# A change to a kernel

A Trainium2 kernel in Tile. Each change is traced through the code before it is run; then its result is given, and at the end why.

## The inputs

From the reference program:

~~~python
D_MODEL = 1024
BATCH = 1
SEQ = 512
DEPTH = 2
N_A_LAYERS = DEPTH // 2
N_B_LAYERS = DEPTH - N_A_LAYERS
D_FF = 256 * ((8 * D_MODEL // 3 + 255) // 256)
CONV_WIDTH = 3
HEAD_DIM = 64
N_HEADS = D_MODEL // (2 * HEAD_DIM)
Q_BLOCK = 128
EPS = 1e-6
LAMBDA_STD = 0.1
kernel_name = "yoco_shortconv_diffattn_macaron"
_drawn_inputs = setup_inputs
def setup_inputs(seed: int = 0) -> dict:
    key = jax.random.key(seed)
    ks = jax.random.split(key, 20)
    f32 = jnp.float32
    nrm = lambda k, shape, fan_in: jax.random.normal(k, shape, f32) * (fan_in ** -0.5)
    return {
        "x": jax.random.normal(ks[0], (BATCH, SEQ, D_MODEL), f32),
        "g_norm": 1.0 + 0.02 * jax.random.normal(ks[1], (DEPTH, 6, D_MODEL), f32),
        "w_ffn_gate": nrm(ks[2], (DEPTH, 2, D_MODEL, D_FF), D_MODEL),
        "w_ffn_up": nrm(ks[3], (DEPTH, 2, D_MODEL, D_FF), D_MODEL),
        "w_ffn_down": nrm(ks[4], (DEPTH, 2, D_FF, D_MODEL), D_FF),
        "w_conv_in": nrm(ks[5], (N_A_LAYERS, D_MODEL, 3 * D_MODEL), D_MODEL),
        "w_conv": nrm(ks[6], (N_A_LAYERS, CONV_WIDTH, D_MODEL), CONV_WIDTH),
        "w_conv_out": nrm(ks[7], (N_A_LAYERS, D_MODEL, D_MODEL), D_MODEL),
        "g_kv": 1.0 + 0.02 * jax.random.normal(ks[8], (D_MODEL,), f32),
        "w_kv": nrm(ks[9], (D_MODEL, 2 * D_MODEL), D_MODEL),
        "w_q": nrm(ks[10], (N_B_LAYERS, D_MODEL, D_MODEL), D_MODEL),
        "lambda_q1": LAMBDA_STD * jax.random.normal(ks[11], (N_B_LAYERS, HEAD_DIM), f32),
        "lambda_k1": LAMBDA_STD * jax.random.normal(ks[12], (N_B_LAYERS, HEAD_DIM), f32),
        "lambda_q2": LAMBDA_STD * jax.random.normal(ks[13], (N_B_LAYERS, HEAD_DIM), f32),
        "lambda_k2": LAMBDA_STD * jax.random.normal(ks[14], (N_B_LAYERS, HEAD_DIM), f32),
        "g_subln": 1.0 + 0.02 * jax.random.normal(ks[15], (N_B_LAYERS, 2 * HEAD_DIM), f32),
        "w_o": nrm(ks[16], (N_B_LAYERS, D_MODEL, D_MODEL), D_MODEL),
    }
def setup_inputs(seed=0):
    import zlib
    import numpy as np
    out = dict(_drawn_inputs(seed))
    spreads = {}
    factors = {'g_kv': 3.571, 'lambda_k2': 2.741, 'g_subln': 5.225}
    for name, (base, spread) in spreads.items():
        noise = np.random.default_rng([zlib.crc32(name.encode()), seed]).standard_normal(out[name].shape)
        drawn = base * np.exp(spread * noise) if base else spread * noise
        out[name] = __import__('jax').numpy.asarray(drawn.astype(out[name].dtype))
    for name, factor in factors.items():
        out[name] = (out[name] * factor).astype(out[name].dtype)
    return out
~~~

## The kernel

This version passes the check below.

~~~python
import math
from contextlib import ExitStack
import concourse.bass as bass
import concourse.tile as tile
from concourse import mybir
from concourse.masks import make_identity
from concourse._compat import with_exitstack
F32 = mybir.dt.float32
F32R = mybir.dt.float32r
BF16 = mybir.dt.bfloat16
AF = mybir.ActivationFunctionType
ALU = mybir.AluOpType
AX = mybir.AxisListType
PSUM = bass.MemoryType.PSUM
P = 128
D = 1024
S = 512
FF = 2816
NK = D // P
NF = FF // P
NH = 8
HD = 64
EPS = 1e-6
CHUNKS = [(0, 7), (7, 14), (14, 22)]
HALVES = [(0, 256), (256, 512)]
FULL = (0, 512)
HEAD_PAIRS = 3
TAIL = 4
POST_FIRST = 4
WUNITS = 7
TEMPS = 4
HALF_TEMPS = 10
RAW = 2
LAMBDA_INIT = 0.8 - 0.6 * math.exp(-0.3 * 1)
MASKED = -3.0e38
@with_exitstack
def yoco_kernel(ctx: ExitStack, tc, i, out):
    nc = tc.nc
    const = ctx.enter_context(tc.tile_pool(name="const", bufs=1))
    xpool = ctx.enter_context(tc.tile_pool(name="xpool", bufs=1))
    apool = ctx.enter_context(tc.tile_pool(name="apool", bufs=5 * NK))
    mpool = ctx.enter_context(tc.tile_pool(name="mpool", bufs=1))
    wraw = ctx.enter_context(tc.tile_pool(name="wraw", bufs=RAW))
    wsp = ctx.enter_context(tc.tile_pool(name="wsp", bufs=WUNITS))
    tpool = ctx.enter_context(tc.tile_pool(name="tpool", bufs=1))
    small = ctx.enter_context(tc.tile_pool(name="small", bufs=4))
    rpool = ctx.enter_context(tc.tile_pool(name="rpool", bufs=1))
    def slot(dtype, name):
        return apool.tile([P, S], dtype, tag="a", name=name)
    def parts_of(name):
        return slot(F32R, name + "_hi"), slot(F32R, name + "_lo")
    def large(dtype, name):
        return mpool.tile([P, 4, 2 + S], dtype, tag="l", name=name, bufs=2)
    def temp(n=S, name="t"):
        if n <= S // 2:
            return tpool.tile([P, S // 2], F32, tag="th", name=name, bufs=HALF_TEMPS)[:, :n]
        return tpool.tile([P, S], F32, tag="t", name=name, bufs=TEMPS)[:, :n]
    ps = ctx.enter_context(tc.tile_pool(name="ps", bufs=6, space=PSUM))
    pst = ctx.enter_context(tc.tile_pool(name="pst", bufs=2, space=PSUM))
    nc.scalar.preload_act_table_set("abs_reciprocal_sqrt_and_small")
    halves = {}
    for n in (D, 2 * HD):
        halves[n] = const.tile([P, P], F32, name=f"half{n}")
        nc.vector.memset(halves[n], -0.5 / n)
    eps = const.tile([P, 1], F32, name="eps")
    nc.vector.memset(eps, EPS)
    gn = const.tile([P, 12, NK], F32, name="gn")
    nc.scalar.dma_start(gn, i["gn"])
    gkv = const.tile([P, NK], F32, name="gkv")
    nc.scalar.dma_start(gkv, i["gkv"])
    wcv = const.tile([P, NK, 3], F32, name="wcv")
    nc.scalar.dma_start(wcv, i["wcv"])
    gsub = const.tile([P, 1], F32, name="gsub")
    nc.scalar.dma_start(gsub, i["gsub"])
    x = xpool.tile([P, NK, S], F32, name="x")
    for k in range(0, NK, 2):
        nc.sync.dma_start(x[:, k : k + 2, :256], i["x"][:, k : k + 2, :256])
    half_g = const.tile([P, 12, NK], F32, name="half_g")
    nc.vector.tensor_scalar_mul(half_g, gn, 0.5)
    def pair_of_units(name):
        hi = wsp.tile([P, 1024], F32R, tag="whi", name=name + "hi")
        lo = wsp.tile([P, 1024], F32R, tag="wlo", name=name + "lo")
        return hi, lo
    def unit(src, n):
        raw = wraw.tile([P, 1024], F32, tag="raw", name="raw")
        nc.sync.dma_start(raw[:, :n], src)
        hi, lo = pair_of_units("w")
        nc.scalar.copy(hi[:, :n], raw[:, :n])
        nc.vector.tensor_tensor(lo[:, :n], raw[:, :n], hi.bitcast(F32)[:, :n], op=ALU.subtract)
        return hi, lo
    def split(dst_hi, dst_lo, src, on_act=True):
        if on_act:
            nc.scalar.copy(dst_hi, src)
        else:
            nc.vector.tensor_copy(dst_hi, src)
        nc.vector.tensor_tensor(dst_lo, src, dst_hi.bitcast(F32), op=ALU.subtract)
    def products(acc, pairs, first=True, last=True):
        n = len(pairs)
        for j, (wh, wl, ah, al) in enumerate(pairs):
            nc.tensor.matmul(acc, wh, ah, start=first and j == 0, stop=False)
            nc.tensor.matmul(acc, wh, al, start=False, stop=False)
            nc.tensor.matmul(acc, wl, ah, start=False, stop=last and j == n - 1)
    def cols(u, k):
        return u[0][:, k * P : (k + 1) * P], u[1][:, k * P : (k + 1) * P]
    def sums(us, t):
        return [ps.tile([P, S], F32, tag="ps", name="acc")[:, : t[1] - t[0]] for _ in us]
    def projects(us, h, t, accs=None, ks=None, nk=None):
        accs = accs or sums(us, t)
        for k in ks or range(len(h)):
            hh, hl = h[k]
            for u, acc in zip(us, accs):
                pair = cols(u, k) + (hh[:, t[0] : t[1]], hl[:, t[0] : t[1]])
                products(acc, [pair], k == 0, k == (nk or len(h)) - 1)
        return accs
    def project(u, h, t):
        return projects([u], h, t)[0]
    def inv_rms(total, dst, n, by_log=False):
        y = temp(n, "n_y")
        if by_log:
            nc.scalar.activation(y, total, AF.Ln, bias=eps, scale=-2.0)
            nc.scalar.activation(y, y, AF.Exp, scale=-0.5)
        else:
            nc.scalar.activation(y, total, AF.Abs_reciprocal_sqrt, bias=eps, scale=-2.0)
        q = temp(n, "n_q")
        nc.scalar.square(q, y)
        nc.vector.scalar_tensor_tensor(q, total, -0.5 * EPS, q, op0=ALU.add, op1=ALU.mult)
        nc.vector.scalar_tensor_tensor(dst, q, 1.5, y, op0=ALU.add, op1=ALU.mult)
    def squares_of(accs, src, m):
        acc = accs[m % 2]
        if m < 2:
            nc.scalar.square(acc, src)
        else:
            sq = temp(src.shape[-1], "sq")
            nc.scalar.square(sq, src)
            nc.vector.tensor_tensor(acc, acc, sq, op=ALU.add)
    def total_of(accs, n):
        tot = pst.tile([P, S], F32, tag="st", name="tot")[:, :n]
        for j, acc in enumerate(accs):
            nc.tensor.matmul(tot, halves[D], acc, start=j == 0, stop=j == 1)
        return tot
    def new_h():
        return [parts_of("h") for _ in range(NK)]
    class Prenorm:
        def __init__(self, gi):
            self.gi, self.h = gi, new_h()
            self.r2 = rpool.tile([P, S], F32, tag="r2", name="r2")
        def hi(self, k, t):
            a, b = t
            nc.scalar.mul(self.h[k][0][:, a:b], x[:, k, a:b], gn[:, self.gi, k : k + 1])
        def lo(self, k, t):
            a, b = t
            hh, hl = self.h[k]
            nc.vector.scalar_tensor_tensor(
                hl[:, a:b],
                x[:, k, a:b],
                gn[:, self.gi, k : k + 1],
                hh.bitcast(F32)[:, a:b],
                op0=ALU.mult,
                op1=ALU.subtract,
            )
        def rest(self, t):
            a, b = t
            accs = [rpool.tile([P, S // 2], F32, tag=z, name=z) for z in ("xacc0", "xacc1")]
            for k in range(NK):
                squares_of(accs, x[:, k, a:b], k)
            inv_rms(total_of(accs, b - a), self.r2[:, a:b], b - a)
    class Store:
        def hi(self, k, t):
            a, b = t
            nc.sync.dma_start(out[:, k, a:b], x[:, k, a:b])
        def lo(self, k, t):
            pass
        def rest(self, t):
            pass
    def post(f, r1, c, t, after, ks=range(NK)):
        a, b = t
        for k in ks:
            d = temp(b - a, "d")
            nc.vector.scalar_tensor_tensor(d, f[k][:, a:b], c[:, k : k + 1], r1, op0=ALU.mult, op1=ALU.mult)
            nc.vector.tensor_tensor(x[:, k, a:b], x[:, k, a:b], d, op=ALU.add)
            after.hi(k, t)
            if k > 0:
                after.lo(k - 1, t)
        if k == NK - 1:
            after.lo(k, t)
    def run(steps):
        for _ in steps:
            pass
    def closing(groups, c, after, then, step=2):
        f = [slot(F32, "f") if p is None else p for p in groups.parts]
        faccs = [rpool.tile([P, S], F32, tag=z, name=z) for z in ("facc0", "facc1")]
        def finish(ms, t):
            a, b = t
            for m, acc in zip(ms, groups(ms, t)):
                if groups.parts[m] is None:
                    nc.scalar.copy(f[m][:, a:b], acc)
                else:
                    nc.vector.tensor_tensor(f[m][:, a:b], f[m][:, a:b], acc, op=ALU.add)
                squares_of([z[:, a:b] for z in faccs], f[m][:, a:b], m)
        def rms(t):
            a, b = t
            for m in range(NK - TAIL, NK):
                finish([m], t)
            r1 = temp(b - a, "r1")
            inv_rms(total_of([z[:, a:b] for z in faccs], b - a), r1, b - a)
            return r1
        for m in range(0, NK - TAIL, step):
            finish(range(m, m + step), FULL)
        one, two = HALVES
        post(f, rms(one), c, one, after)
        r1 = rms(two)
        ahead = then(one)
        next(ahead, None)
        after.rest(one)
        post(f, r1, c, two, after, range(POST_FIRST))
        next(ahead, None)
        post(f, r1, c, two, after, range(POST_FIRST, NK))
        run(ahead)
        after.rest(two)
        run(then(two))
    class Groups:
        def __init__(self, load, a, parts=None):
            self.load, self.a, self.units, self.begun = load, a, {}, ()
            self.parts = parts or [None] * NK
        def __call__(self, ms, t):
            for m in ms:
                if m not in self.units:
                    self.units[m] = self.load(m)
            us = [self.units[m] for m in ms]
            if self.begun and list(ms) == [0]:
                return projects(us, self.a, t, *self.begun)
            return projects(us, self.a, t)
        def begin(self, ks):
            if not self.begun:
                self.units[0] = self.load(0)
                self.begun = sums([0], FULL), None
            projects([self.units[0]], self.a, FULL, self.begun[0], ks, NK)
            self.begun = self.begun[0], range(ks[-1] + 1, NK)
    def ffn(l, s, h, pn, extra=None):
        r2 = pn.r2
        parts = [None] * NK
        load = lambda m: (unit(i["wg"][l, s, m], 1024), unit(i["wu"][l, s, m], 1024))
        us, act = [], []
        def gate(accs, t, a):
            p, q = t
            n = q - p
            g, up = accs
            gs = temp(n, "gs")
            nc.vector.tensor_tensor(gs, g, r2[:, p:q], op=ALU.mult)
            us = temp(n, "us")
            nc.vector.tensor_tensor(us, up, r2[:, p:q], op=ALU.mult)
            nc.scalar.activation(gs, gs, AF.Silu)
            nc.vector.tensor_tensor(us, us, gs, op=ALU.mult)
            split(a[0][:, p:q], a[1][:, p:q], us)
        def start():
            us.extend(load(m) for m in range(HEAD_PAIRS))
            act.extend(parts_of("act") for _ in range(HEAD_PAIRS))
        def head(t, first=False):
            if not us:
                start()
            if first:
                accs = [project(u, h, t) for m in range(2) for u in us[m]]
            else:
                accs = projects([*us[0], *us[1]], h, t)
            yield
            gate(accs[:2], t, act[0])
            gate(accs[2:], t, act[1])
            yield
            for m in range(2, HEAD_PAIRS):
                gate(projects(us[m], h, t), t, act[m])
        def body(after, then):
            for ci, (m0, m1) in enumerate(CHUNKS):
                a = act if ci == 0 else []
                for m in range(m0 + len(a), m1):
                    a.append(parts_of("act"))
                    gate(projects(load(m), h, FULL), FULL, a[-1])
                n = m1 - m0
                down = Groups(lambda m: unit(i["wd"][l, s, m][:, m0 * P : m1 * P], n * P), a, parts)
                if ci == 0 and extra is not None:
                    extra()
                if ci == len(CHUNKS) - 1:
                    closing(down, half_g[:, 6 * l + (1 if s == 0 else 5), :], after, then)
                    continue
                for m in range(NK):
                    (acc,) = down([m], FULL)
                    if parts[m] is None:
                        parts[m] = slot(F32, "f")
                        nc.scalar.copy(parts[m], acc)
                    else:
                        nc.vector.tensor_tensor(parts[m], parts[m], acc, op=ALU.add)
        head.start = start
        return head, body
    def conv(l, h, pn):
        r2 = pn.r2
        rr = rpool.tile([P, S], F32, tag="rr", name="rr")
        y, us, cus = [], [], []
        load = lambda m: [unit(i["wci"][j * NK + m], 1024) for j in (1, 2, 0)]
        def tile_of(m, t, accs):
            p, q = t
            n = q - p
            c, u, b = accs
            cs = temp(n, "cs")
            nc.scalar.copy(cs, c)
            if m == 0:
                nc.scalar.square(rr[:, p:q], r2[:, p:q])
            if p == 0:
                if m % 4 == 0:
                    z = large(F32, "cu")
                    nc.vector.memset(z[:, :, 0:2], 0.0)
                    cus.extend(z[:, k, :] for k in range(4))
                y.append(parts_of("y"))
            cu = cus[m]
            v = cu[:, 2 + p : 2 + q]
            nc.vector.tensor_tensor(v, u, cs, op=ALU.mult)
            nc.vector.tensor_tensor(v, v, rr[:, p:q], op=ALU.mult)
            z = temp(n, "z")
            nc.scalar.mul(z, v, wcv[:, m, 2:3])
            nc.vector.scalar_tensor_tensor(z, cu[:, 1 + p : 1 + q], wcv[:, m, 1:2], z, op0=ALU.mult, op1=ALU.add)
            nc.vector.scalar_tensor_tensor(z, cu[:, p:q], wcv[:, m, 0:1], z, op0=ALU.mult, op1=ALU.add)
            nc.vector.tensor_tensor(z, z, b, op=ALU.mult)
            nc.vector.tensor_tensor(z, z, r2[:, p:q], op=ALU.mult)
            split(y[m][0][:, p:q], y[m][1][:, p:q], z)
        def head(t):
            if t[0] == 0:
                us.extend(load(m) for m in range(2))
            accs = projects(us[0], h, t)
            yield
            tile_of(0, t, accs)
            yield
            tile_of(1, t, projects(us[1], h, t))
        def body(after, then):
            for m in range(2, NK):
                tile_of(m, FULL, projects(load(m), h, FULL))
            closing(Groups(lambda m: unit(i["wco"][m], 1024), y), gn[:, 6 * l + 3, :], after, then)
        return head, body
    def attention(l, h, pn, xkv):
        c = const
        ident = c.tile([P, P], F32, name="ident")
        make_identity(nc, ident)
        ident16 = c.tile([P, P], BF16, name="ident16")
        nc.vector.tensor_copy(ident16, ident)
        mask = c.tile([P, P], BF16, name="mask")
        nc.gpsimd.memset(mask, 0.0)
        nc.gpsimd.affine_select(
            out=mask, in_=mask, compare_op=ALU.is_ge, fill=MASKED, base=0, pattern=[[-1, P]], channel_multiplier=1
        )
        gs = c.tile([P, 1], F32, name="gs")
        nc.vector.tensor_scalar_mul(gs, gsub, 1.0 - LAMBDA_INIT)
        lam = temp(4 * HD, "lam")
        nc.scalar.dma_start(lam, i["lam"].broadcast_to([P, 4 * HD]))
        lprod = temp(2 * HD, "lprod")
        nc.vector.tensor_tensor(lprod, lam[:, : 2 * HD], lam[:, 2 * HD :], op=ALU.mult)
        lsum = c.tile([P, 2], F32, name="lsum")
        nc.vector.reduce_sum(lsum, lprod.rearrange("p (n d) -> p n d", d=HD), axis=AX.X)
        lexp = c.tile([P, 2], F32, name="lexp")
        nlam = c.tile([P, 1], F32, name="nlam")
        NB = S // P
        r2 = pn.r2
        us, qs = [], []
        def query(n, t, acc):
            a, b = t
            nc.vector.tensor_tensor(qs[n][:, a:b], acc, r2[:, a:b], op=ALU.mult)
        def head(t):
            if t[0] == 0:
                us.extend(unit(i["wq"][n], 1024) for n in range(4))
                qs.extend(slot(F32, "q") for _ in range(NH))
            accs = projects(us, h, t)
            yield
            for n, acc in enumerate(accs):
                query(n, t, acc)
        def body(after, then):
            table = tc.keep_in_program_order(nc.scalar.preload_act_table_set("natural_log_exp_and_others"))
            with tc.issue_after(table.ins):
                nc.scalar.activation(lexp, lsum, AF.Exp)
            nc.vector.tensor_tensor(nlam, lexp[:, 1:2], lexp[:, 0:1], op=ALU.subtract)
            nc.vector.tensor_scalar_add(nlam, nlam, -LAMBDA_INIT)
            hkv = new_h()
            for n in range(len(us), NH):
                query(n, FULL, project(unit(i["wq"][n], 1024), h, FULL))
                if n < NH - 1:
                    for k in range(3 * (n - 4), min(3 * (n - 3), NK)):
                        split(hkv[k][0], hkv[k][1], xkv[k])
            v = {}
            def values(half):
                accs = [ps.tile([P, S], F32, tag="ps", name="v_acc") for _ in range(NB)]
                for kk in range(NK // 2):
                    uh, ul = unit(i["wv"][half][:, kk * 1024 : (kk + 1) * 1024], 1024)
                    for j in range(2):
                        k = 2 * kk + j
                        for tt in range(NB):
                            ah, al = (z[:, tt * P : (tt + 1) * P] for z in hkv[k])
                            wh, wl = (z[:, j * S : (j + 1) * S] for z in (uh, ul))
                            nc.tensor.matmul(accs[tt], ah, wh, start=k == 0, stop=False)
                            nc.tensor.matmul(accs[tt], al, wh, start=False, stop=False)
                            nc.tensor.matmul(accs[tt], ah, wl, start=False, stop=k == NK - 1)
                for tt in range(NB):
                    v[half, tt] = parts_of("v")
                    split(*v[half, tt], accs[tt])
            kacc, ku, kq, aT, mixed, pv = {}, {}, {}, {}, {}, {}
            def keys(n, k0, k1):
                if k0 == 0:
                    kacc[n] = ps.tile([P, S], F32, tag="ps", name="k_acc")
                    ku[n] = unit(i["wk"][n], 1024)
                for k in range(k0, k1):
                    products(kacc[n], [cols(ku[n], k) + tuple(hkv[k])], k == 0, k == NK - 1)
                if k1 == NK:
                    split(kq[n][2], kq[n][3], kacc[n])
            def queries(n):
                hi, lo = pair_of_units("kq")
                kq[n] = [hi[:, :S], lo[:, :S], hi[:, S:], lo[:, S:]]
                split(kq[n][0], kq[n][1], qs[n])
            def scores(n, *qts):
                qh, ql, kh, kl = kq[n]
                nq = len(qts)
                top = small.tile([P, 2, nq], F32, tag="top", name="top")
                sc = []
                banks = [ps.tile([P, S], F32, tag="ps", name="sc") for _ in range(2)]
                at = 0
                for z, qt in enumerate(qts):
                    w = (qt + 1) * P
                    qq = slice(qt * P, w)
                    sc.append([bank[:, at : at + w] for bank in banks])
                    at += w
                    for j, (q, k) in enumerate(((qh, kh), (qh, kl), (ql, kh))):
                        for cc, s in enumerate(sc[z]):
                            r = slice(cc * HD, (cc + 1) * HD)
                            nc.tensor.matmul(s, q[r, qq], k[r, :w], start=j == 0, stop=False)
                    for cc, s in enumerate(sc[z]):
                        nc.tensor.matmul(s[:, qt * P :], ident16, mask, start=False, stop=True)
                        nc.vector.tensor_reduce(top[:, cc, z : z + 1], s, axis=AX.X, op=ALU.max)
                neg = small.tile([P, 2, nq], F32, tag="neg", name="neg")
                nc.vector.tensor_scalar_mul(neg, top, -(HD**-0.5))
                sums = small.tile([P, 2, nq], F32, tag="sums", name="sums")
                inv = small.tile([P, 2, nq], F32, tag="inv", name="inv")
                pe = {}
                for z, qt in enumerate(qts):
                    for cc in range(2):
                        pe[cc, z] = temp((qt + 1) * P, "e")
                        nc.scalar.activation(
                            pe[cc, z],
                            sc[z][cc],
                            AF.Exp,
                            bias=neg[:, cc, z : z + 1],
                            scale=HD**-0.5,
                            accum_out=sums[:, cc, z : z + 1],
                        )
                nc.vector.reciprocal(inv, sums)
                nl = small.tile([P, nq], F32, tag="nl", name="nl")
                nc.vector.tensor_scalar_mul(nl, inv[:, 1, :], nlam)
                for z, qt in enumerate(qts):
                    p, m = pe[0, z], pe[1, z]
                    nc.scalar.mul(m, m, nl[:, z : z + 1])
                    nc.vector.scalar_tensor_tensor(p, p, inv[:, 0, z : z + 1], m, op0=ALU.mult, op1=ALU.add)
                    mixed[n, qt] = p
            def block(z, j, qt):
                return z[:, (3 * j + qt) * P : (3 * j + NB) * P]
            def turn(n, qt):
                if qt == NB - 1:
                    aT[n] = [large(F32R, z).rearrange("p a b -> p (a b)")[:, : 13 * P] for z in ("aT_hi", "aT_lo")]
                tr = pst.tile([P, NB, P], F32, tag="st", name="tr")
                for j in range(qt + 1):
                    nc.tensor.transpose(tr[:, j, :], mixed[n, qt][:, j * P : (j + 1) * P], ident)
                dst = [z.rearrange("p (j s) -> p j s", s=P)[:, qt : 4 * qt + 1 : 3, :] for z in aT[n]]
                split(*dst, tr[:, : qt + 1, :])
            def attend(n):
                oacc = ps.tile([P, S], F32, tag="ps", name="oacc")
                e0 = (n % 4) * P
                for j in range(NB):
                    vh, vl = (z[:, e0 : e0 + P] for z in v[n // 4, j])
                    ah, al = (block(z, j, j) for z in aT[n])
                    q = slice(j * P, S)
                    nc.tensor.matmul(oacc[:, q], vh, ah, start=j == 0, stop=False)
                    nc.tensor.matmul(oacc[:, q], vh, al, start=False, stop=False)
                    nc.tensor.matmul(oacc[:, q], vl, ah, start=False, stop=j == NB - 1)
                nc.scalar.copy(qs[n], oacc)
                pv[n] = temp(S, "osq")
                nc.scalar.square(pv[n], qs[n])
            def sub_norm(n):
                tot = pst.tile([P, S], F32, tag="st", name="otot")
                nc.tensor.matmul(tot, halves[2 * HD], pv[n], start=True, stop=True)
                ro = temp(S, "ro")
                inv_rms(tot, ro, S, by_log=True)
                nc.vector.scalar_tensor_tensor(qs[n], qs[n], gs, ro, op0=ALU.mult, op1=ALU.mult)
            on = []
            wo = Groups(lambda m: unit(i["wo"][m], 1024), on)
            def normed(*ns):
                for n in ns:
                    on.append(parts_of("on"))
                    split(*on[n], qs[n])
            values(0)
            queries(0)
            keys(0, 0, NK)
            values(1)
            scores(0, 3)
            for n in range(NH):
                more = n < NH - 1
                scores(n, 2)
                if more:
                    queries(n + 1)
                    keys(n + 1, 0, 4)
                else:
                    normed(4, 5)
                    wo.begin(range(0, 4))
                if n > 0:
                    attend(n - 1)
                turn(n, 3)
                if more:
                    keys(n + 1, 4, NK)
                else:
                    wo.begin(range(4, 6))
                scores(n, 1, 0)
                if n > 0:
                    sub_norm(n - 1)
                if n == 5:
                    normed(0, 1, 2, 3)
                turn(n, 2)
                if more:
                    scores(n + 1, 3)
                turn(n, 1)
                turn(n, 0)
            normed(6)
            attend(NH - 1)
            sub_norm(NH - 1)
            normed(7)
            closing(wo, gn[:, 6 * l + 3, :], after, then, step=1)
        return head, body
    xkv = []
    def keep():
        for _ in range(2):
            z = large(F32, "xkv")
            xkv.extend(z[:, k, :S] for k in range(4))
        for k in range(NK):
            nc.vector.scalar_tensor_tensor(xkv[k], x[:, k, :], gkv[:, k : k + 1], pn.r2, op0=ALU.mult, op1=ALU.mult)
    subs = [
        lambda p: ffn(0, 0, p.h, p),
        lambda p: conv(0, p.h, p),
        lambda p: ffn(0, 1, p.h, p),
        lambda p: ffn(1, 0, p.h, p, keep),
        lambda p: attention(1, p.h, p, xkv),
        lambda p: ffn(1, 1, p.h, p),
    ]
    pn = Prenorm(0)
    head, body = subs[0](pn)
    head.start()
    for k in range(0, NK, 4):
        nc.sync.dma_start(x[:, k : k + 4, 256:], i["x"][:, k : k + 4, 256:])
    for t in HALVES:
        for k in range(NK):
            pn.hi(k, t)
            pn.lo(k, t)
        pn.rest(t)
        run(head(t, t[0] == 0))
    for j in range(1, len(subs)):
        nxt = Prenorm(2 * j)
        head, next_body = subs[j](nxt)
        body(nxt, head)
        body, pn = next_body, nxt
    body(Store(), lambda t: iter(()))
def _tiles(w):
    k, m = w.shape
    return w.reshape(k // P, P, m // P, P).transpose(2, 1, 0, 3).reshape(m // P, P, k)
def _cols(v):
    import numpy as np
    return np.moveaxis(v.reshape(*v.shape[:-1], NK, P), -1, 0)
def kernel(**inputs):
    import numpy as np
    import concourse.bacc as bacc
    from concourse.bass_utils import run_bass_kernel_spmd
    a = {k: np.asarray(v) for k, v in inputs.items()}
    stack = lambda w: np.stack([np.stack([_tiles(z) for z in y]) for y in w])
    w_kv = a["w_kv"]
    arrays = {
        "x": a["x"].reshape(S, NK, P).transpose(2, 1, 0),
        "gn": _cols(a["g_norm"].reshape(12, D)),
        "gkv": _cols(a["g_kv"]),
        "wg": stack(a["w_ffn_gate"]),
        "wu": stack(a["w_ffn_up"]),
        "wd": stack(a["w_ffn_down"]),
        "wci": _tiles(a["w_conv_in"][0]),
        "wcv": np.moveaxis(_cols(a["w_conv"][0]), 1, 2),
        "wco": _tiles(a["w_conv_out"][0]),
        "wk": _tiles(w_kv[:, :D]),
        "wv": w_kv[:, D:].reshape(NK, P, 2, S).transpose(2, 1, 0, 3).reshape(2, P, NK * S),
        "wq": _tiles(a["w_q"][0]),
        "wo": _tiles(a["w_o"][0]),
        "lam": np.stack([a[n][0] for n in ("lambda_q1", "lambda_q2", "lambda_k1", "lambda_k2")]).reshape(1, 4 * HD),
        "gsub": a["g_subln"].reshape(P, 1),
    }
    arrays = {f"in_{k}": np.ascontiguousarray(v) for k, v in arrays.items()}
    nc = bacc.Bacc("TRN2", target_bir_lowering=False, num_devices=1)
    aps = {
        k[3:]: nc.dram_tensor(k, v.shape, mybir.dt.from_np(v.dtype), kind="ExternalInput").ap()
        for k, v in arrays.items()
    }
    out = nc.dram_tensor("out_x", (P, NK, S), F32, kind="ExternalOutput").ap()
    with tile.TileContext(nc) as tc:
        yoco_kernel(tc, aps, out)
    r = run_bass_kernel_spmd(nc, [arrays], core_ids=[0])
    y = np.asarray(r.results[0]["out_x"])
    return np.ascontiguousarray(y.transpose(2, 1, 0)).reshape(1, S, D)
~~~

## The check

Each version is built for the chip and then run in the instruction-level simulator with its race detector on. The run must end, and the outputs must be finite and agree with the reference within bounds. A version can fail by a data race, a semaphore race, a deadlock, NaN or inf, wrong values, a read of memory that it has not written, or a refusal by the build. The simulator fills memory that was never written with NaN and refuses most reads of bytes that still belong to an earlier tile. Tile gives a tile its slot at its first write; tiles of one tag take their slots in the order in which the code first writes them, while other ready work may be reordered; a deadlock over slots is found when the kernel is built.

## Change 1, to the kernel above

~~~diff
--- before.py
+++ after.py
@@ -22,6 +22,7 @@
 HD = 64
 EPS = 1e-6
 CHUNKS = [(0, 7), (7, 14), (14, 22)]
+LAST_CHUNKS = [(0, 8), (8, 16), (16, 22)]
 HALVES = [(0, 256), (256, 512)]
 FULL = (0, 512)
 HEAD_PAIRS = 3
@@ -73,20 +74,24 @@
     gsub = const.tile([P, 1], F32, name="gsub")
     nc.scalar.dma_start(gsub, i["gsub"])
     x = xpool.tile([P, NK, S], F32, name="x")
-    for k in range(0, NK, 2):
-        nc.sync.dma_start(x[:, k : k + 2, :256], i["x"][:, k : k + 2, :256])
+    def load_x(k, n, t):
+        nc.sync.dma_start(x[:, k : k + n, t[0] : t[1]], i["x"][:, k : k + n, t[0] : t[1]])
     half_g = const.tile([P, 12, NK], F32, name="half_g")
     nc.vector.tensor_scalar_mul(half_g, gn, 0.5)
     def pair_of_units(name):
         hi = wsp.tile([P, 1024], F32R, tag="whi", name=name + "hi")
         lo = wsp.tile([P, 1024], F32R, tag="wlo", name=name + "lo")
         return hi, lo
-    def unit(src, n):
+    def unit(src, n, pieces=1, between=lambda: None):
         raw = wraw.tile([P, 1024], F32, tag="raw", name="raw")
-        nc.sync.dma_start(raw[:, :n], src)
         hi, lo = pair_of_units("w")
-        nc.scalar.copy(hi[:, :n], raw[:, :n])
-        nc.vector.tensor_tensor(lo[:, :n], raw[:, :n], hi.bitcast(F32)[:, :n], op=ALU.subtract)
+        for j in range(pieces):
+            if j > 0:
+                between()
+            z = slice(j * n // pieces, (j + 1) * n // pieces)
+            nc.sync.dma_start(raw[:, z], src[:, z])
+            nc.scalar.copy(hi[:, z], raw[:, z])
+            nc.vector.tensor_tensor(lo[:, z], raw[:, z], hi.bitcast(F32)[:, z], op=ALU.subtract)
         return hi, lo
     def split(dst_hi, dst_lo, src, on_act=True):
         if on_act:
@@ -164,14 +169,6 @@
             for k in range(NK):
                 squares_of(accs, x[:, k, a:b], k)
             inv_rms(total_of(accs, b - a), self.r2[:, a:b], b - a)
-    class Store:
-        def hi(self, k, t):
-            a, b = t
-            nc.sync.dma_start(out[:, k, a:b], x[:, k, a:b])
-        def lo(self, k, t):
-            pass
-        def rest(self, t):
-            pass
     def post(f, r1, c, t, after, ks=range(NK)):
         a, b = t
         for k in ks:
@@ -183,6 +180,7 @@
                 after.lo(k - 1, t)
         if k == NK - 1:
             after.lo(k, t)
+    idents = []
     def run(steps):
         for _ in steps:
             pass
@@ -220,26 +218,95 @@
         run(then(two))
     class Groups:
         def __init__(self, load, a, parts=None):
-            self.load, self.a, self.units, self.begun = load, a, {}, ()
+            self.load, self.a, self.units, self.begun = load, a, {}, {}
             self.parts = parts or [None] * NK
+        def take(self, m):
+            if m not in self.units:
+                self.units[m] = self.load(m)
+            return self.units[m]
         def __call__(self, ms, t):
-            for m in ms:
-                if m not in self.units:
-                    self.units[m] = self.load(m)
-            us = [self.units[m] for m in ms]
-            if self.begun and list(ms) == [0]:
-                return projects(us, self.a, t, *self.begun)
+            us = [self.take(m) for m in ms]
+            if ms[0] in self.begun and t == FULL:
+                return projects(us, self.a, t, *self.begun[ms[0]])
             return projects(us, self.a, t)
-        def begin(self, ks):
-            if not self.begun:
-                self.units[0] = self.load(0)
-                self.begun = sums([0], FULL), None
-            projects([self.units[0]], self.a, FULL, self.begun[0], ks, NK)
-            self.begun = self.begun[0], range(ks[-1] + 1, NK)
+        def begin(self, m, ks):
+            accs = self.begun[m][0] if m in self.begun else sums([m], FULL)
+            projects([self.take(m)], self.a, FULL, accs, ks, NK)
+            self.begun[m] = accs, range(ks[-1] + 1, NK)
+    class ByTokens:
+        def __init__(self, src):
+            self.src = src
+            self.f = {}
+            self.x = {}
+            for z in range(2):
+                both = large(F32, "xt").rearrange("p a b -> p (a b)")
+                for j in range(4):
+                    self.x[2 * z + j // 2, j % 2] = both[:, j * S : (j + 1) * S]
+        def load_g(self):
+            self.g = [slot(F32, "g") for _ in range(2)]
+            for z, half in enumerate(self.g):
+                nc.scalar.dma_start(half, i["gtok"][:, z * S : (z + 1) * S].broadcast_to([P, S]))
+                nc.vector.tensor_scalar_mul(half, half, 0.5)
+        def turn(self, tt):
+            for half in range(2):
+                tr = pst.tile([P, S], F32, tag="st", name="xtr")
+                for j in range(4):
+                    nc.tensor.transpose(
+                        tr[:, j * P : (j + 1) * P], x[:, 4 * half + j, tt * P : (tt + 1) * P], idents[0]
+                    )
+                nc.scalar.copy(self.x[tt, half], tr)
+        def __call__(self, m0, m1, a, last):
+            us = {}
+            if last:
+                self.load_g()
+            order = [(tt, half) for half in range(2) for tt in range(S // P)]
+            for tt, half in sorted(order) if last else order:
+                if half not in us:
+                    us[half] = [
+                        unit(self.src[half][:, m * S : (m + 2) * S], 2 * S) for m in range(m0, m1, 2)
+                    ]
+                acc = ps.tile([P, S], F32, tag="ps", name="d_acc")
+                for k in range(m1 - m0):
+                    ah, al = (z[:, tt * P : (tt + 1) * P] for z in a[k])
+                    wh, wl = (z[:, k % 2 * S : (k % 2 + 1) * S] for z in us[half][k // 2])
+                    nc.tensor.matmul(acc, ah, wh, start=k == 0, stop=False)
+                    nc.tensor.matmul(acc, al, wh, start=False, stop=False)
+                    nc.tensor.matmul(acc, ah, wl, start=False, stop=k == m1 - m0 - 1)
+                if m0 == 0:
+                    self.f[tt, half] = slot(F32, "f")
+                    nc.scalar.copy(self.f[tt, half], acc)
+                else:
+                    f = self.f[tt, half]
+                    nc.vector.tensor_tensor(f, f, acc, op=ALU.add)
+                if last:
+                    self.finish(tt, half)
+        def finish(self, tt, half):
+            f = self.f[tt, half]
+            if half == 0:
+                self.sums = small.tile([P, 2], F32, tag="top", name="fsum")
+            sq = slot(F32, "sq")
+            nc.scalar.activation(sq, f, AF.Square, accum_out=self.sums[:, half : half + 1])
+            nc.vector.tensor_tensor(self.scaled(tt, half), f, self.g[half], op=ALU.mult)
+            if half == 0:
+                return
+            tot = small.tile([P, 1], F32, tag="nl", name="ftot")
+            nc.vector.tensor_scalar(
+                tot, self.sums[:, 0:1], self.sums[:, 1:2], -0.5 / D, op0=ALU.add, op1=ALU.mult
+            )
+            r = small.tile([P, 1], F32, tag="nl", name="fr")
+            inv_rms(tot, r, 1)
+            for z in range(2):
+                y = self.scaled(tt, z)
+                nc.vector.scalar_tensor_tensor(y, y, r, self.x[tt, z], op0=ALU.mult, op1=ALU.add)
+                nc.sync.dma_start(out[tt][:, z * S : (z + 1) * S], y)
+        def scaled(self, tt, half):
+            if (tt, half, "s") not in self.f:
+                self.f[tt, half, "s"] = slot(F32, "fg")
+            return self.f[tt, half, "s"]
     def ffn(l, s, h, pn, extra=None):
         r2 = pn.r2
         parts = [None] * NK
-        load = lambda m: (unit(i["wg"][l, s, m], 1024), unit(i["wu"][l, s, m], 1024))
+        load = lambda m, *cut: (unit(i["wg"][l, s, m], 1024, *cut), unit(i["wu"][l, s, m], 1024))
         us, act = [], []
         def gate(accs, t, a):
             p, q = t
@@ -252,8 +319,8 @@
             nc.scalar.activation(gs, gs, AF.Silu)
             nc.vector.tensor_tensor(us, us, gs, op=ALU.mult)
             split(a[0][:, p:q], a[1][:, p:q], us)
-        def start():
-            us.extend(load(m) for m in range(HEAD_PAIRS))
+        def start(*cut):
+            us.extend(load(m, *(cut if m == 0 else ())) for m in range(HEAD_PAIRS))
             act.extend(parts_of("act") for _ in range(HEAD_PAIRS))
         def head(t, first=False):
             if not us:
@@ -268,14 +335,23 @@
             yield
             for m in range(2, HEAD_PAIRS):
                 gate(projects(us[m], h, t), t, act[m])
-        def body(after, then):
-            for ci, (m0, m1) in enumerate(CHUNKS):
+        def body(after=None, then=None):
+            chunks = CHUNKS if then else LAST_CHUNKS
+            if not then:
+                by_tokens = ByTokens(i["wdt"])
+            for ci, (m0, m1) in enumerate(chunks):
                 a = act if ci == 0 else []
                 for m in range(m0 + len(a), m1):
                     a.append(parts_of("act"))
                     gate(projects(load(m), h, FULL), FULL, a[-1])
+                if not then:
+                    by_tokens(m0, m1, a, ci == len(chunks) - 1)
+                    if ci == 0:
+                        for tt in range(S // P):
+                            by_tokens.turn(tt)
+                    continue
                 n = m1 - m0
-                down = Groups(lambda m: unit(i["wd"][l, s, m][:, m0 * P : m1 * P], n * P), a, parts)
+                down = Groups(lambda m: unit(i["wd"][2 * l + s, m][:, m0 * P : m1 * P], n * P), a, parts)
                 if ci == 0 and extra is not None:
                     extra()
                 if ci == len(CHUNKS) - 1:
@@ -337,6 +413,7 @@
         c = const
         ident = c.tile([P, P], F32, name="ident")
         make_identity(nc, ident)
+        idents.append(ident)
         ident16 = c.tile([P, P], BF16, name="ident16")
         nc.vector.tensor_copy(ident16, ident)
         mask = c.tile([P, P], BF16, name="mask")
@@ -494,25 +571,27 @@
             scores(0, 3)
             for n in range(NH):
                 more = n < NH - 1
-                scores(n, 2)
                 if more:
                     queries(n + 1)
                     keys(n + 1, 0, 4)
-                else:
+                scores(n, 2)
+                if not more:
                     normed(4, 5)
-                    wo.begin(range(0, 4))
+                    wo.begin(0, range(0, 4))
                 if n > 0:
                     attend(n - 1)
                 turn(n, 3)
                 if more:
                     keys(n + 1, 4, NK)
                 else:
-                    wo.begin(range(4, 6))
+                    wo.begin(0, range(4, 6))
                 scores(n, 1, 0)
                 if n > 0:
                     sub_norm(n - 1)
                 if n == 5:
                     normed(0, 1, 2, 3)
+                if not more:
+                    wo.begin(1, range(0, 6)); wo.begin(2, range(0, 6))
                 turn(n, 2)
                 if more:
                     scores(n + 1, 3)
@@ -541,21 +620,28 @@
     ]
     pn = Prenorm(0)
     head, body = subs[0](pn)
-    head.start()
-    for k in range(0, NK, 4):
-        nc.sync.dma_start(x[:, k : k + 4, 256:], i["x"][:, k : k + 4, 256:])
-    for t in HALVES:
-        for k in range(NK):
-            pn.hi(k, t)
-            pn.lo(k, t)
-        pn.rest(t)
-        run(head(t, t[0] == 0))
+    one, two = HALVES
+    def first(k, n, t):
+        load_x(k, n, t)
+        for j in range(k, k + n):
+            pn.hi(j, t)
+            pn.lo(j, t)
+    first(0, 2, one)
+    head.start(2, lambda: (first(2, 2, one), first(4, 2, one), first(6, 2, one)))
+    ahead = head(one, True)
+    next(ahead)
+    pn.rest(one)
+    first(0, 4, two)
+    first(4, 4, two)
+    run(ahead)
+    pn.rest(two)
+    run(head(two))
     for j in range(1, len(subs)):
         nxt = Prenorm(2 * j)
         head, next_body = subs[j](nxt)
         body(nxt, head)
         body, pn = next_body, nxt
-    body(Store(), lambda t: iter(()))
+    body()
 def _tiles(w):
     k, m = w.shape
     return w.reshape(k // P, P, m // P, P).transpose(2, 1, 0, 3).reshape(m // P, P, k)
@@ -575,7 +661,7 @@
         "gkv": _cols(a["g_kv"]),
         "wg": stack(a["w_ffn_gate"]),
         "wu": stack(a["w_ffn_up"]),
-        "wd": stack(a["w_ffn_down"]),
+        "wd": stack(a["w_ffn_down"].reshape(1, 4, FF, D)[:, :3])[0],
         "wci": _tiles(a["w_conv_in"][0]),
         "wcv": np.moveaxis(_cols(a["w_conv"][0]), 1, 2),
         "wco": _tiles(a["w_conv_out"][0]),
@@ -583,6 +669,8 @@
         "wv": w_kv[:, D:].reshape(NK, P, 2, S).transpose(2, 1, 0, 3).reshape(2, P, NK * S),
         "wq": _tiles(a["w_q"][0]),
         "wo": _tiles(a["w_o"][0]),
+        "wdt": a["w_ffn_down"][1, 1].reshape(NF, P, 2, S).transpose(2, 1, 0, 3).reshape(2, P, NF * S),
+        "gtok": a["g_norm"].reshape(12, D)[11:],
         "lam": np.stack([a[n][0] for n in ("lambda_q1", "lambda_q2", "lambda_k1", "lambda_k2")]).reshape(1, 4 * HD),
         "gsub": a["g_subln"].reshape(P, 1),
     }
@@ -592,9 +680,9 @@
         k[3:]: nc.dram_tensor(k, v.shape, mybir.dt.from_np(v.dtype), kind="ExternalInput").ap()
         for k, v in arrays.items()
     }
-    out = nc.dram_tensor("out_x", (P, NK, S), F32, kind="ExternalOutput").ap()
+    out = nc.dram_tensor("out_x", (S // P, P, D), F32, kind="ExternalOutput").ap()
     with tile.TileContext(nc) as tc:
         yoco_kernel(tc, aps, out)
     r = run_bass_kernel_spmd(nc, [arrays], core_ids=[0])
     y = np.asarray(r.results[0]["out_x"])
-    return np.ascontiguousarray(y.transpose(2, 1, 0)).reshape(1, S, D)
+    return y.reshape(1, S, D)
~~~

### Trace

1. Hunks in order.
   - `LAST_CHUNKS` is added: 8, 8 and 6 feature tiles.
   - The `x` loads become `load_x`. `unit` may load, copy and subtract in pieces, calling `between` from the second piece on. `Store` goes.
   - `Groups.begun` becomes a dict per output tile.
   - `ByTokens` is new: tag "l" (2 slots), tag "a" (40), whi/wlo (7), ps (6 banks), pst (2), small "top"/"nl" (4 each), input `gtok`.
   - `body()` of the last FFN takes the token path. `wd` is indexed `[2 * l + s, m]`.
   - In attention, `queries`/`keys` move before `scores(n, 2)`, and `wo.begin` also covers tiles 1 and 2.
   - The prologue is reordered. Host arrays and the output shape change.

2. Piecewise `unit`. For `load(0, 2, between)` the gate weights give z = 0:512, then 512:1024; each piece is DMAed, copied to `hi`, then subtracted. Every other call has one piece, 0:n, n = 896 or 1024, matching the source width. All n columns are written before a matmul reads them.

3. Prologue. Is any `h` or `x` column read before its write? `first(0, 2, one)` and the three calls in `between` load x tiles 0..7, columns 0:256, and write their hi and lo. `head(one, True)` is a generator, so its products run at `next(ahead)`, after all eight. It stops at the yield before `gate`, holding four ps banks. `pn.rest(one)` writes `r2[:, 0:256]`, and `run(ahead)` then gates with it. Columns 256:512 come from `first(0, 4, two)` and `first(4, 4, two)`, before `pn.rest(two)` and `head(two)`.
   Could the sync loads form a cycle over two raw slots? The third raw load waits for the copies of raw 0; its second piece and the x loads are written earlier. No later instruction is needed, and six weight units fit seven slots.

4. `Groups`. `begin(0, range(0, 4))` makes one accumulator and starts at k = 0; `begin(0, range(4, 6))` resumes with `begun[0][0]`; tiles 1 and 2 run k = 0..5. In `closing`, step is 1, so `ms[0]` is 0, 1, 2 with `t == FULL`: k = 6, 7 run and stop falls at k = 7. Tile 3 is fresh; tiles 4..7 run by halves and are never begun. `on[0..5]` exist, from n = 5 and from `normed(4, 5)` at n = 7; `sub_norm(5)` ran at n = 6.

5. PSUM in attention. In a middle trip, n = 3, `kacc[4]` stays open over `scores(3, 2)` (2 banks) and `attend(2)` (1): four, with six present. At n = 7, begun 0 plus two score banks is three; then begun 0, 1, 2 plus `oacc` of `attend(7)` is four. Open groups lie in separate banks, so a start flag clears no other group's bits, which the Trainium skill's PSUM page places at bank by quadrant. Weight units: kq[3], kq[4], ku[4] are three; later kq[7], wo 0, 1, 2 are four of seven. `kq[n]` was completed in the previous trip, so moving `queries(n + 1)` earlier takes nothing `scores(n, 2)` needs.

6. Tag "a" in the last FFN, 40 slots. Chunk 0: h 16, act 8 pairs = 16, then `self.f` 8, total exactly 40. Does another tile persist? Attention's `on` ends with its wo products, its `f` with `post`, q with `normed`; no next Prenorm is made. So 40 suffices. Chunk 1: its 16 acts follow release of chunk 0's, whose last readers are the chunk 0 products, earlier in the code. Chunk 2: h 16 + acts 12 + f 8 = 36, g 2 = 38. The first `sq` and `fg` can fill the remaining two, and h is free after the last gate, whose projects precede them. Afterwards f 8, acts 12, g 2, fg 8 and sq stay below 40.

7. Weight slots on the token path. Chunks 0 and 1 need four units per half, eight in all against seven. Does this block? Outside the last chunk `order` does half 0 for all four token tiles, then half 1; unit 8 waits only for half 0 products already written. In the last chunk the sorted order alternates halves, but m = 16, 18, 20 gives three units each, six together. That is why the smaller chunk matters, and it fits.

8. Product indices. `wdt[half, p, m*512+s]` is w[m*128+p, half*512+s]. For chunk 1, k = 5: m = 13 is in unit 2 (m = 12, 13), columns 512:1024, by `k // 2` and `k % 2`. The stationary `a[k][:, tt*128:...]` is 128 by 128, moving 512 columns, output one bank. Start is only at k = 0, stop at k = 7 or 5. `f` is copied at m0 == 0 and added to thereafter.

9. Residual. `turn(tt)` transposes x[:, 4*half+j, tokens] into columns j*128, giving features half*512 + j*128 + p. All 512 columns are written before `nc.scalar.copy`. `both` holds 4*514 = 2056 elements and uses 2048. The two "l" slots belonged to aT[7], last read in `attend(7)`. `idents[0]` is a constant tile appended at subs[4], before this body. Attention's closing is the last writer of x.

10. Normalisation. `accum_out` writes sums column 0, then 1. `tot = (s0+s1) * (-0.5/D)` is the same convention as `halves[D]`, so `inv_rms` forms (mean+eps)^-0.5 with its correction. `temp(1)` returns one column of a half temp; all operands are [P,1] fp32 in SBUF, legal for ScalarE and VectorE. `gtok` is row 11, halved; the old index was 6+5 = 11. Final: y*r + x. Per token tile one "top" and two "nl" slots are taken; four each are rotated, and readers precede reuse.

11. Broadcast and host side. `gtok` is (1, 1024); a [1,512] slice broadcast to 128 rows has the same form as `lam`. `wd` becomes (3, 8, P, FF), indices 0, 1, 2 used. `out[tt]` is [P, 1024], and (4,128,1024) reshaped is token-major, as the host returns it. All eight pieces are written.

12. Weighing. No SBUF tag grows. The riskiest access is the exact fill of 40 "a" slots in the last FFN's chunk 0, closed by there being no next Prenorm, so nothing else holds one; second is the eighth weight unit, closed by the half-major `order`. The remaining doubt is the builder's handling of the new operand forms. A pass is forecast.

Verdict before the run: it passes the check (chance of passing: 89 in 100).

### Result

The version passed the check.

## Why change 1 passed

A near version deadlocked:

~~~text
DeadlockException: Deadlock detected!
Tile act_hi_14612 (needed by I-14682, InstTensorCopy from kernel.py::98) is waiting for a slot of tag 'a' of pool 'apool' (bufs=40); all of that tag's slots are held by act_hi_14108, act_hi_14180, act_hi_14252, act_hi_14324, act_hi_14396, act_hi_14468, act_hi_14540, act_lo_14109, act_lo_14181, act_lo_14253, act_lo_14325, act_lo_14397, act_lo_14469, act_lo_14541, f_13845, f_13872, f_13899, f_13926, f_13977, f_14004, f_14031, f_14058, g_13428, g_13429, h_hi_10525, h_hi_10527, h_hi_10529, h_hi_10531, h_hi_10533, h_hi_10535, h_hi_10537, h_hi_10539, h_lo_10526, h_lo_10528, h_lo_10530, h_lo_10532, h [cut]
[cut]
~~~

From that version to this one:

~~~diff
--- before.py
+++ after.py
@@ -235,11 +235,7 @@
             self.begun[m] = accs, range(ks[-1] + 1, NK)
     class ByTokens:
-        def __init__(self, src, gi):
+        def __init__(self, src):
             self.src = src
             self.f = {}
-            self.g = [slot(F32, "g") for _ in range(2)]
-            for z, half in enumerate(self.g):
-                nc.scalar.dma_start(half, i["gtok"][:, z * S : (z + 1) * S].broadcast_to([P, S]))
-                nc.vector.tensor_scalar_mul(half, half, 0.5)
             self.x = {}
             for z in range(2):
@@ -247,4 +243,9 @@
                 for j in range(4):
                     self.x[2 * z + j // 2, j % 2] = both[:, j * S : (j + 1) * S]
+        def load_g(self):
+            self.g = [slot(F32, "g") for _ in range(2)]
+            for z, half in enumerate(self.g):
+                nc.scalar.dma_start(half, i["gtok"][:, z * S : (z + 1) * S].broadcast_to([P, S]))
+                nc.vector.tensor_scalar_mul(half, half, 0.5)
         def turn(self, tt):
             for half in range(2):
@@ -257,4 +258,6 @@
         def __call__(self, m0, m1, a, last):
             us = {}
+            if last:
+                self.load_g()
             order = [(tt, half) for half in range(2) for tt in range(S // P)]
             for tt, half in sorted(order) if last else order:
@@ -336,5 +339,5 @@
             chunks = CHUNKS if then else LAST_CHUNKS
             if not then:
-                by_tokens = ByTokens(i["wdt"], 11)
+                by_tokens = ByTokens(i["wdt"])
             for ci, (m0, m1) in enumerate(chunks):
                 a = act if ci == 0 else []
~~~

In the last FFN the tightest place is chunk 1, in tag `a` (40 slots). `h` holds 16 until the chunk 2 projections, and `self.f`, written in chunk 0, holds 8. Eight `act` pairs add 16, exactly 40. No pair can go early: each is read by all eight `d_acc` accumulators, `ps` has six banks, and no accumulator can finish without the eighth pair.

`load_g`, called only under `if last:`, keeps the two `g` tiles out of that sum. Their first writes then come after chunk 2's acts, where `h` 16, `f` 8, acts 12 and `g` 2 make 38.

The near version wrote `g` in `ByTokens.__init__`, before chunk 0, and it stayed live until `finish` in the last chunk. Its message lists seven `act_hi`, seven `act_lo`, eight `f`, `g_13428` and `g_13429`, then `h` tiles until the cut: 14 + 8 + 2 + 16 = 40, taking `h` as 16. The eighth `act_hi_14612` waits for ever. The rule that slots are given at first write comes from the check's text; that a tile keeps its slot while reads of it are still to come is inferred from the holders that the message lists.

Chunk 0 wanted 16 + 16 + 2 + 8 = 42 there, yet its eight `f` exist. Likely the last two accumulators waited in `ps` until the products released the acts.

On a chip. No chip run of this version is shown, and a pass in the simulator leaves that open.

The trace in hindsight. The forecast was right. Step 6 decided it, but it summed chunks 0 and 2 and left chunk 1 at "its 16 acts follow release of chunk 0's", without adding `h` 16 + `f` 8 + acts 16 = 40. Nor did it name `if last:` as what keeps `g` out of that sum.

Step 12 is false in "The riskiest access is the exact fill of 40 "a" slots in the last FFN's chunk 0": the binding fill is chunk 1's. The near run got through chunk 0 with two `g` tiles more and stopped at chunk 1's eighth pair.

The pass settles, for the build and simulator, step 12's doubt over the builder's handling of new operand forms, and the eight weight units of step 7. No step rested on left-out lines.

To carry over. When a change adds long-lived tiles to a shared tag, sum the slots for every chunk, the middle ones included, and check where each tile is first written and last read. An overfull sum deadlocks where the readers that would release slots need the waiting tile.
